# A change to a kernel

A Trainium2 kernel in Tile. Each change is traced through the code before it is run; then its result is given, and at the end why.

## The inputs

From the reference program:

~~~python
D_MODEL = 1024
BATCH = 1
SEQ = 512
DEPTH = 2
GRID_W = 64
N_MIXERS = 4
GROUP_WIDTH = D_MODEL // N_MIXERS
HEAD_DIM = 64
Q_BLOCK = 128
EPS = 1e-6
NA_HEADS = GROUP_WIDTH // HEAD_DIM
NA_WIN_ROWS = 8
NA_WIN_COLS = 16
DIFF_HEADS = GROUP_WIDTH // HEAD_DIM
DIFF_QK_DIM = HEAD_DIM // 2
DIFF_V_DIM = HEAD_DIM
GQA_HEADS = GROUP_WIDTH // HEAD_DIM
GQA_KV_HEADS = GQA_HEADS // 2
ROPE_THETA = 10000.0
MLA_HEADS = GROUP_WIDTH // HEAD_DIM
MLA_Q_LORA = GROUP_WIDTH
MLA_KV_LORA = GROUP_WIDTH // 2
MLA_NOPE_DIM = HEAD_DIM
MLA_ROPE_DIM = HEAD_DIM // 2
MLA_V_DIM = HEAD_DIM
D_FF = -(-8 * D_MODEL // (3 * 256)) * 256
IN_SIZES = (
    NA_HEADS * HEAD_DIM, NA_HEADS * HEAD_DIM, NA_HEADS * HEAD_DIM,
    DIFF_HEADS * 2 * DIFF_QK_DIM, DIFF_HEADS * 2 * DIFF_QK_DIM, DIFF_HEADS * DIFF_V_DIM,
    GQA_HEADS * HEAD_DIM, GQA_KV_HEADS * HEAD_DIM, GQA_KV_HEADS * HEAD_DIM,
    MLA_Q_LORA, MLA_KV_LORA, MLA_ROPE_DIM,
)
IN_WIDTH = sum(IN_SIZES)
def setup_inputs(seed: int = 0) -> dict:
    key = jax.random.key(seed)
    ks = jax.random.split(key, 21)
    def normal(k, shape, scale):
        return scale * jax.random.normal(k, shape, jnp.float32)
    def gain(k, shape):
        return 1.0 + normal(k, shape, 0.05)
    return {
        "x": normal(ks[0], (BATCH, SEQ, D_MODEL), 1.0),
        "pre_mix_norm": gain(ks[1], (DEPTH, D_MODEL)),
        "w_in": normal(ks[2], (DEPTH, D_MODEL, IN_WIDTH), D_MODEL ** -0.5),
        "na_rel_bias": normal(ks[3], (DEPTH, NA_HEADS, 2 * NA_WIN_ROWS - 1, 2 * NA_WIN_COLS - 1), 0.1),
        "diff_lambda_q1": normal(ks[4], (DEPTH, DIFF_QK_DIM), 0.1),
        "diff_lambda_k1": normal(ks[5], (DEPTH, DIFF_QK_DIM), 0.1),
        "diff_lambda_q2": normal(ks[6], (DEPTH, DIFF_QK_DIM), 0.1),
        "diff_lambda_k2": normal(ks[7], (DEPTH, DIFF_QK_DIM), 0.1),
        "diff_subln": gain(ks[8], (DEPTH, DIFF_V_DIM)),
        "gqa_q_norm": gain(ks[9], (DEPTH, HEAD_DIM)),
        "gqa_k_norm": gain(ks[10], (DEPTH, HEAD_DIM)),
        "mla_q_norm": gain(ks[11], (DEPTH, MLA_Q_LORA)),
        "mla_kv_norm": gain(ks[12], (DEPTH, MLA_KV_LORA)),
        "mla_w_uq": normal(ks[13], (DEPTH, MLA_Q_LORA, MLA_HEADS * (MLA_NOPE_DIM + MLA_ROPE_DIM)), MLA_Q_LORA ** -0.5),
        "mla_w_ukv": normal(ks[14], (DEPTH, MLA_KV_LORA, MLA_HEADS * (MLA_NOPE_DIM + MLA_V_DIM)), MLA_KV_LORA ** -0.5),
        "w_o": normal(ks[15], (DEPTH, MIX_WIDTH, D_MODEL), MIX_WIDTH ** -0.5),
        "post_mix_norm": gain(ks[16], (DEPTH, D_MODEL)),
        "pre_ffn_norm": gain(ks[17], (DEPTH, D_MODEL)),
        "ffn_w_gate_up": normal(ks[18], (DEPTH, D_MODEL, 2 * D_FF), D_MODEL ** -0.5),
        "ffn_w_down": normal(ks[19], (DEPTH, D_FF, D_MODEL), D_FF ** -0.5),
        "post_ffn_norm": gain(ks[20], (DEPTH, D_MODEL)),
    }
def setup_inputs(seed=0):
    import zlib
    import numpy as np
    out = dict(_drawn_inputs(seed))
    spreads = {}
    factors = {'na_rel_bias': 3.024,
     'diff_lambda_q2': 15.057,
     'gqa_q_norm': 8.0,
     'gqa_k_norm': 8.0,
     'mla_q_norm': 7.344,
     'mla_kv_norm': 4.343,
     'diff_lambda_q1': 2.822}
    for name, (base, spread) in spreads.items():
        noise = np.random.default_rng([zlib.crc32(name.encode()), seed]).standard_normal(out[name].shape)
        drawn = base * np.exp(spread * noise) if base else spread * noise
        out[name] = __import__('jax').numpy.asarray(drawn.astype(out[name].dtype))
    for name, factor in factors.items():
        out[name] = (out[name] * factor).astype(out[name].dtype)
    return out
~~~

## The kernel

This version passes the check below.

~~~python
import math
from contextlib import ExitStack
import concourse.bass as bass
import concourse.tile as tile
from concourse import mybir
from concourse.masks import make_identity
from concourse._compat import with_exitstack
F32 = mybir.dt.float32
F32R = mybir.dt.float32r
AF = mybir.ActivationFunctionType
ALU = mybir.AluOpType
AX = mybir.AxisListType
P = 128
S = 512
D = 1024
DEPTH = 2
EPS = 1e-6
NT = S // P
ND = D // P
NF = 2816 // P
CH = 1024
ATTN_SCALE = 64 ** -0.5
DIFF_SCALE = 32 ** -0.5
MLA_SCALE = 96 ** -0.5
@with_exitstack
def encoder_kernel(
    ctx: ExitStack,
    tc: tile.TileContext,
    x, win_f, win_v, win_g, win_m, wuq, wukv, wo, wgu, wdn, nrm, natab, alibi,
    gqw, mlw, subw, lamv, cosg, sing, cosk, sink, cosq, sinq, out,
):
    nc = tc.nc
    V, A, G, PE, SP = nc.vector, nc.scalar, nc.gpsimd, nc.tensor, nc.sync
    const = ctx.enter_context(tc.tile_pool(name="const", bufs=1))
    wp = ctx.enter_context(tc.tile_pool(name="wp", bufs=1))
    gp = ctx.enter_context(tc.tile_pool(name="gp", bufs=1))
    sm = ctx.enter_context(tc.tile_pool(name="sm", bufs=1))
    ps = ctx.enter_context(tc.tile_pool(name="ps", bufs=1, space=bass.MemoryType.PSUM))
    PSB = {"mm": 2, "sc": 3, "tp": 2, "av": 1}
    def bank(tag):
        return ps.tile([P, 512], F32, name=f"ps_{tag}", tag=tag, bufs=PSB[tag])
    def small(n, tag, bufs=8):
        return sm.tile([P, n], F32, name=tag, tag=tag, bufs=bufs)
    ident = const.tile([P, P], F32, name="ident")
    make_identity(nc, ident)
    mhalf = const.tile([P, 8], F32, name="mhalf")
    V.memset(mhalf, -0.5)
    bones = const.tile([P, 2], F32, name="bones")
    V.memset(bones, 0.0)
    V.memset(bones[0:64, 0:1], 1.0)
    V.memset(bones[64:128, 1:2], 1.0)
    cosg_t = const.tile([P, NT, 64], F32, name="cosg_t")
    sing_t = const.tile([P, NT, 64], F32, name="sing_t")
    cosk_t = const.tile([P, NT, 32], F32, name="cosk_t")
    sink_t = const.tile([P, NT, 32], F32, name="sink_t")
    xs = gp.tile([P, NT, D], F32, name="xs")
    for t in range(NT):
        SP.dma_start(xs[:, t, :], x[:, t, :])
    def load_norm(l, j):
        w = gp.tile([P, D], F32, name="nw", tag="nw", bufs=1)
        SP.dma_start(w, nrm[l, j])
        return w
    wcnt = [0]
    def load_w(src, n, lo_eng="v"):
        raw = wp.tile([P, CH], F32, name="raw", tag="raw", bufs=3)
        hi = wp.tile([P, CH], F32R, name="whi", tag="whi", bufs=4)
        lo = wp.tile([P, CH], F32R, name="wlo", tag="wlo", bufs=4)
        SP.dma_start(raw[:, :n], src)
        A.activation(hi[:, :n], raw[:, :n], AF.Copy)
        e = G if lo_eng == "g" else V
        e.tensor_tensor(lo[:, :n], raw[:, :n], hi[:, :n].bitcast(F32), ALU.subtract)
        return hi, lo
    def rstd_from(ss, n, inv):
        r = small(n, "rs")
        V.tensor_scalar(r, ss, inv, EPS, ALU.mult, ALU.add)
        o = small(n, "rstd")
        G.tensor_tensor(o, r, mhalf[:, :n], ALU.pow)
        return o
    def split(dst_hi, dst_lo, src, scale=None):
        if scale is None:
            A.activation(dst_hi, src, AF.Copy)
            V.tensor_tensor(dst_lo, src, dst_hi.bitcast(F32), ALU.subtract)
        else:
            A.activation(dst_hi, src, AF.Copy if isinstance(scale, float) else AF.Identity, scale=scale)
            V.scalar_tensor_tensor(dst_lo, src, scale, dst_hi.bitcast(F32), ALU.mult, ALU.subtract)
    def mm3(o, lh, ll, rh, rl, start, stop):
        PE.matmul(o, lh, rh, start=start, stop=False)
        PE.matmul(o, ll, rh, start=False, stop=False)
        PE.matmul(o, lh, rl, start=False, stop=stop)
    def prenorm_tile(t, w, hT_h, hT_l, wk):
        ss = small(1, "ss")
        junk = wk.tile([P, D], F32, name="junk", tag="junk", bufs=1)
        A.activation(junk, xs[:, t, :], AF.Square, accum_out=ss)
        r = rstd_from(ss, 1, 1.0 / D)
        xn = wk.tile([P, D], F32, name="xn", tag="xn", bufs=1)
        V.scalar_tensor_tensor(xn, xs[:, t, :], r, w, ALU.mult, ALU.mult)
        for g in range(2):
            tp = bank("tp")
            for j in range(4):
                d = 4 * g + j
                PE.transpose(tp[:, j * P:(j + 1) * P], xn[:, d * P:(d + 1) * P], ident)
            tv = tp.rearrange("p (j q) -> p j q", j=4)
            split(hT_h[:, 4 * g:4 * g + 4, t * P:(t + 1) * P],
                  hT_l[:, 4 * g:4 * g + 4, t * P:(t + 1) * P], tv)
    def postnorm_tile(t, halves, w, tmp):
        ss = small(2, "ss2")
        for h in range(2):
            junk = tmp()
            A.activation(junk, halves[h], AF.Square, accum_out=ss[:, h:h + 1])
        st = small(1, "sst")
        V.tensor_tensor(st, ss[:, 0:1], ss[:, 1:2], ALU.add)
        r = rstd_from(st, 1, 1.0 / D)
        for h in range(2):
            sl = slice(h * 512, (h + 1) * 512)
            u = tmp()
            V.scalar_tensor_tensor(u, halves[h], r, w[:, sl], ALU.mult, ALU.mult)
            V.tensor_tensor(xs[:, t, sl], xs[:, t, sl], u, ALU.add)
    def new_hT():
        h = gp.tile([P, ND, S], F32R, name="hT_h", tag="hT_h")
        lo = gp.tile([P, ND, S], F32R, name="hT_l", tag="hT_l")
        return h, lo
    SP.dma_start(cosg_t, cosg)
    SP.dma_start(sing_t, sing)
    SP.dma_start(cosk_t, cosk)
    SP.dma_start(sink_t, sink)
    def mixers(l, hT_h, hT_l, ap):
        done = set()
        def stk():
            return ap.tile([P, S], F32R, name="stk", tag="stk", bufs=14)
        def tmp():
            return ap.tile([P, S], F32, name="tmp", tag="tmp", bufs=2)
        def new_mix():
            return ap.tile([P, S], F32, name="mix", tag="mix", bufs=ND)
        def new_p():
            return ap.tile([P, S], F32, name="p", tag="p", bufs=8)
        def new_v():
            return ap.tile([P, NT, P], F32R, name="v", tag="v", bufs=8)
        def new_tab():
            return ap.tile([P, CH], F32, name="tab", tag="tab", bufs=2)
        def proj_feat(src):
            hi, lo = load_w(src, 1024, "g")
            o = bank("mm")
            for d in range(ND):
                sl = slice(d * P, (d + 1) * P)
                mm3(o, hi[:, sl], lo[:, sl], hT_h[:, d, :], hT_l[:, d, :], d == 0, d == ND - 1)
                if d % 2 == 1:
                    yield 1.3
            return o
        def load_tok(src, n):
            return [load_w(src[c], 2 * n, "g") for c in range(4)]
        def proj_tok(ws, n, t):
            o = bank("mm")
            for d in range(ND):
                hi, lo = ws[d // 2]
                sl = slice((d % 2) * n, (d % 2) * n + n)
                tt = slice(t * P, (t + 1) * P)
                mm3(o[:, :n], hT_h[:, d, tt], hT_l[:, d, tt], hi[:, sl], lo[:, sl], d == 0, d == ND - 1)
                if d % 2 == 1:
                    yield 1.3
            return o
        def hl(src, scale=None):
            h, lo = stk(), stk()
            split(h, lo, src, scale)
            return h, lo
        def cp(dst, src):
            SP.dma_start(dst.bitcast(F32), src.bitcast(F32))
        def put_v(tiles, t, src):
            for j, vt in enumerate(tiles):
                s_ = src[:, j * 64:(j + 1) * 64]
                A.activation(vt[:, t, 0:64], s_, AF.Copy)
                V.tensor_tensor(vt[:, t, 64:128], s_, vt[:, t, 0:64].bitcast(F32), ALU.subtract)
        def pair_q(o, scale):
            h, lo = hl(o, scale)
            qa, qb = stk(), stk()
            cp(qa[0:64, :], h[0:64, :])
            cp(qa[64:128, :], lo[0:64, :])
            cp(qb[0:64, :], h[64:128, :])
            cp(qb[64:128, :], lo[64:128, :])
            return qa, qb
        def pair_k(o):
            h, lo = hl(o)
            res = []
            for b in range(2):
                kh, kl = stk(), stk()
                for c in range(2):
                    cp(kh[c * 64:c * 64 + 64, :], h[b * 64:b * 64 + 64, :])
                    cp(kl[c * 64:c * 64 + 64, :], lo[b * 64:b * 64 + 64, :])
                res.append((kh, kl))
            return res
        lambda_init = 0.8 - 0.6 * math.exp(-0.3 * l)
        lv = tmp()
        SP.dma_start(lv[:, 0:P], lamv[l])
        lm = small(64, "lm", 1)
        V.tensor_tensor(lm[:, 0:32], lv[:, 0:32], lv[:, 32:64], ALU.mult)
        V.tensor_tensor(lm[:, 32:64], lv[:, 64:96], lv[:, 96:128], ALU.mult)
        ls = small(2, "ls", 1)
        V.tensor_reduce(ls, lm.rearrange("p (a b) -> p a b", a=2), AX.X, ALU.add)
        le = small(2, "le", 1)
        A.activation(le, ls, AF.Exp)
        nlam = small(1, "nlam", 1)
        V.tensor_tensor(nlam, le[:, 1:2], le[:, 0:1], ALU.subtract)
        V.tensor_scalar(nlam, nlam, -lambda_init, None, ALU.add)
        sw = small(1, "sw", 1)
        SP.dma_start(sw, subw[l])
        V.tensor_scalar(sw, sw, 1.0 - lambda_init, None, ALU.mult)
        gw = ap.tile([P, P], F32, name="gw", tag="gw", bufs=1)
        SP.dma_start(gw, gqw[l])
        mw = small(3, "mw", 1)
        SP.dma_start(mw, mlw[l])
        vts = [None] * ND * 2
        Q = {}
        K = {}
        def proj_stream():
            def diff_stacks(pr):
                o = yield from proj_feat(win_f[l, 2 * pr])
                h, lo = hl(o, DIFF_SCALE)
                qs = []
                for j in range(4):
                    q = stk()
                    for c, s_ in enumerate((h, h, lo, lo)):
                        cp(q[32 * c:32 * c + 32, :], s_[32 * j:32 * j + 32, :])
                    qs.append(q)
                o = yield from proj_feat(win_f[l, 2 * pr + 1])
                h, lo = hl(o)
                ks = []
                for j in range(4):
                    k = stk()
                    for c, s_ in enumerate((h, lo, h, lo)):
                        cp(k[32 * c:32 * c + 32, :], s_[32 * j:32 * j + 32, :])
                    ks.append(k)
                for hh in range(2):
                    Q["df", 2 * pr + hh] = qs[2 * hh:2 * hh + 2]
                    K["df", 2 * pr + hh] = ks[2 * hh:2 * hh + 2]
                done.add(f"df{pr}")
            yield from diff_stacks(0)
            ws = load_tok(win_v[l], 512)
            for j in range(8):
                vts[j] = new_v()
            for t in range(NT):
                o = yield from proj_tok(ws, 512, t)
                put_v(vts[0:8], t, o)
            done.add("v")
            yield from diff_stacks(1)
            for pr in range(2):
                o = yield from proj_feat(win_f[l, 4 + 2 * pr])
                qs = pair_q(o, ATTN_SCALE)
                o = yield from proj_feat(win_f[l, 5 + 2 * pr])
                ks = pair_k(o)
                for hh in range(2):
                    Q["na", 2 * pr + hh] = qs[hh]
                    K["na", 2 * pr + hh] = ks[hh]
                done.add(f"na{pr}")
            ws = load_tok(win_m[l], 416)
            kr = tmp().rearrange("p (t c) -> p t c", t=NT)
            G.memset(kr[:, :, 0:64], 0.0)
            cn = [new_mix().rearrange("p (t c) -> p t c", t=NT) for _ in range(3)]
            for t in range(NT):
                o = yield from proj_tok(ws, 416, t)
                jk = tmp()
                ss = small(2, "mss")
                A.activation(jk[:, 0:256], o[:, 0:256], AF.Square, accum_out=ss[:, 0:1])
                A.activation(jk[:, 256:384], o[:, 256:384], AF.Square, accum_out=ss[:, 1:2])
                V.tensor_scalar(ss[:, 0:1], ss[:, 0:1], 0.5, None, ALU.mult)
                r = rstd_from(ss, 2, 1.0 / 128)
                for j in range(3):
                    V.tensor_scalar(cn[j][:, t, :], o[:, j * P:(j + 1) * P], r[:, j // 2:j // 2 + 1], None, ALU.mult)
                ks_ = small(32, "kst", 2)
                V.tensor_tensor(kr[:, t, 64:96], o[:, 384:416], cosk_t[:, t, :], ALU.mult)
                V.tensor_tensor(ks_[:, 0:16], o[:, 400:416], sink_t[:, t, 0:16], ALU.mult)
                V.tensor_tensor(ks_[:, 16:32], o[:, 384:400], sink_t[:, t, 16:32], ALU.mult)
                V.tensor_tensor(kr[:, t, 64:96], kr[:, t, 64:96], ks_, ALU.add)
            cT = []
            for j in range(3):
                tp = bank("tp")
                for t in range(NT):
                    PE.transpose(tp[:, t * P:(t + 1) * P], cn[j][:, t, :], ident)
                h, lo = stk(), stk()
                split(h, lo, tp, mw[:, j:j + 1])
                cT.append((h, lo))
                yield 0.5
            tp = bank("tp")
            for t in range(NT):
                PE.transpose(tp[0:96, t * P:(t + 1) * P], kr[:, t, 0:96], ident)
            krs = stk()
            split(krs[64:96, :], krs[96:128, :], tp[64:96, :])
            uh, ul = load_w(wuq[l], 1024, "g")
            kh_, kl_ = load_w(wukv[l], 512, "g")
            yield 0.5
            def proj_q(m):
                o = bank("mm")
                for j in range(2):
                    sl = slice((j * 4 + m) * P, (j * 4 + m + 1) * P)
                    mm3(o, uh[:, sl], ul[:, sl], cT[j][0], cT[j][1], j == 0, j == 1)
                return o
            co, si = new_mix(), new_mix()
            SP.dma_start(co, cosq)
            SP.dma_start(si, sinq)
            o1 = proj_q(2)
            o2 = proj_q(3)
            V.scalar_tensor_tensor(co, o1, MLA_SCALE, co, ALU.mult, ALU.mult)
            V.scalar_tensor_tensor(si, o2, MLA_SCALE, si, ALU.mult, ALU.mult)
            V.tensor_tensor(co, co, si, ALU.add)
            yield 2.6
            qr = hl(co)
            for j in range(4):
                vts[12 + j] = new_v()
            for t in range(NT):
                o = bank("mm")
                tt = slice(t * P, (t + 1) * P)
                mm3(o[:, :256], cT[2][0][:, tt], cT[2][1][:, tt], kh_[:, 256:512], kl_[:, 256:512], True, True)
                put_v(vts[12:16], t, o)
                yield 0.35
            for pr in range(2):
                qn = hl(proj_q(pr), MLA_SCALE)
                o = bank("mm")
                sl = slice(pr * P, (pr + 1) * P)
                mm3(o, kh_[:, sl], kl_[:, sl], cT[2][0], cT[2][1], True, True)
                kn = hl(o)
                for hh in range(2):
                    b = slice(64 * hh, 64 * hh + 64)
                    b2 = slice(64 * pr + 32 * hh, 64 * pr + 32 * hh + 32)
                    s4 = [stk() for _ in range(4)]
                    for i in range(2):
                        cp(s4[i][0:64, :], qn[i][b, :])
                        cp(s4[i][64:96, :], qr[i][b2, :])
                        cp(s4[2 + i][0:64, :], kn[i][b, :])
                        cp(s4[2 + i][64:96, :], krs[64 + 32 * i:96 + 32 * i, :])
                    Q["ml", 2 * pr + hh] = s4[0:2]
                    K["ml", 2 * pr + hh] = s4[2:4]
                done.add(f"ml{pr}")
                yield 2.0
            ws = load_tok(win_g[l], 512)
            for j in range(2):
                vts[8 + j] = new_v()
            qk = [new_mix().rearrange("p (t c) -> p t c", t=NT) for _ in range(3)]
            for t in range(NT):
                o = yield from proj_tok(ws, 512, t)
                jk = tmp()
                A.activation(jk[:, 0:384], o[:, 0:384], AF.Square)
                ss = small(6, "gss")
                V.tensor_reduce(ss, jk[:, 0:384].rearrange("p (a b) -> p a b", a=6), AX.X, ALU.add)
                r = rstd_from(ss, 6, 1.0 / 64)
                nf = tmp()[:, 0:384]
                n = nf.rearrange("p (a b) -> p a b", a=6)
                V.tensor_tensor(n, o[:, 0:384].rearrange("p (a b) -> p a b", a=6),
                                r.rearrange("p (a b) -> p a b", b=1).broadcast_to([P, 6, 64]), ALU.mult)
                put_v(vts[8:10], t, o[:, 384:512])
                for a, b, c in ((0, 4, 0), (4, 6, 64)):
                    wb = gw[:, c:c + 64].rearrange("p (a b) -> p a b", a=1).broadcast_to([P, b - a, 64])
                    G.tensor_tensor(n[:, a:b, :], n[:, a:b, :], wb, ALU.mult)
                for j in range(3):
                    cb = cosg_t[:, t, :].rearrange("p (a b) -> p a b", a=1).broadcast_to([P, 2, 64])
                    G.tensor_tensor(qk[j][:, t, :].rearrange("p (a b) -> p a b", a=2), n[:, 2 * j:2 * j + 2, :], cb, ALU.mult)
                rt = tmp()[:, 0:384].rearrange("p (a b) -> p a b", a=6)
                for a in range(2):
                    for b in range(2):
                        d0 = a * 32 + b * 16
                        s0 = a * 32 + (1 - b) * 16
                        sb_ = sing_t[:, t, d0:d0 + 16].rearrange("p (a b) -> p a b", a=1).broadcast_to([P, 6, 16])
                        V.tensor_tensor(rt[:, :, d0:d0 + 16], n[:, :, s0:s0 + 16], sb_, ALU.mult)
                for j in range(3):
                    dst = qk[j][:, t, :].rearrange("p (a b) -> p a b", a=2)
                    V.tensor_tensor(dst, dst, rt[:, 2 * j:2 * j + 2, :], ALU.add)
            def tposed(j):
                tp = bank("tp")
                for t in range(NT):
                    PE.transpose(tp[:, t * P:(t + 1) * P], qk[j][:, t, :], ident)
                return tp
            ks = pair_k(tposed(2))
            yield 0.5
            for pr in range(2):
                qs = pair_q(tposed(pr), ATTN_SCALE)
                for hh in range(2):
                    Q["gq", 2 * pr + hh] = qs[hh]
                    K["gq", 2 * pr + hh] = ks[pr]
                done.add(f"gq{pr}")
                yield 0.5
        stream = proj_stream()
        def pump(us):
            while us > 0:
                try:
                    us -= next(stream)
                except StopIteration:
                    return
        def need(key):
            while key not in done:
                next(stream)
        def softmax_raw(o, bias, dst):
            if bias is None:
                nm = small(1, "nm")
                V.tensor_reduce(nm, o, AX.X, ALU.max, negate=True)
                src = o
            else:
                src = ap.tile([P, S], F32, name="s", tag="s", bufs=2)
                mx = small(1, "mx")
                V.tensor_tensor_reduce(src, o, bias, 1.0, -3.0e38, ALU.add, ALU.max, accum_out=mx)
                nm = small(1, "nm")
                V.tensor_scalar(nm, mx, -1.0, None, ALU.mult)
            den = small(1, "den")
            A.activation(dst, src, AF.Exp, bias=nm, accum_out=den)
            r = small(1, "rden")
            V.reciprocal(r, den)
            return r
        def soft_step(hd, qt):
            kind, i = hd["key"]
            q, k = Q[hd["key"]], K[hd["key"]]
            tt = slice(qt * P, (qt + 1) * P)
            p1 = new_p()
            hd["p"].append(p1)
            if kind == "df":
                p2 = ap.tile([P, S], F32, name="p2", tag="p2", bufs=1)
                rs = []
                for s_, p in ((0, p1), (1, p2)):
                    o = bank("sc")
                    PE.matmul(o, q[s_][:, tt], k[s_], start=True, stop=True)
                    rs.append(softmax_raw(o, hd["tab"][:, 384 - P * qt:896 - P * qt], p))
                lr = small(1, "lr")
                V.tensor_tensor(lr, rs[1], nlam, ALU.mult)
                G.tensor_scalar(p2, p2, lr, 1.0, ALU.mult, ALU.mult)
                V.scalar_tensor_tensor(p1, p1, rs[0], p2, ALU.mult, ALU.add)
                return
            o = bank("sc")
            b = None
            if kind == "ml":
                mm3(o, q[0][0:96, tt], q[1][0:96, tt], k[0][0:96, :], k[1][0:96, :], True, True)
            else:
                PE.matmul(o, q[:, tt], k[0], start=True, stop=False)
                PE.matmul(o, q[:, tt], k[1], start=False, stop=True)
                if kind == "na":
                    b = hd["tab"][:, (7 - 2 * qt) * 64:(7 - 2 * qt) * 64 + S]
            r = softmax_raw(o, b, p1)
            G.tensor_scalar(p1, p1, r, 1.0, ALU.mult, ALU.mult)
        def tp_step(hd, kt):
            tp = bank("tp")
            for qt in range(NT):
                PE.transpose(tp[:, qt * P:(qt + 1) * P], hd["p"][qt][:, kt * P:(kt + 1) * P], ident)
            ph = ap.tile([P, S], F32R, name="pTh", tag="pTh", bufs=2)
            pl = ap.tile([P, S], F32R, name="pTl", tag="pTl", bufs=2)
            split(ph, pl, tp)
            hd["pT"].append((ph, pl))
        def av_step(hd, kt):
            if kt == 0:
                hd["av"] = bank("av")
            ph, pl = hd["pT"][kt]
            PE.matmul(hd["av"], hd["v"][:, kt, :], ph, start=(kt == 0), stop=False)
            PE.matmul(hd["av"], hd["v"][:, kt, :], pl, start=False, stop=(kt == NT - 1))
        def fin_step(hd):
            up = ap.tile([64, S], F32, name="avu", tag="avu", bufs=1)
            A.activation(up, hd["av"][64:128, :], AF.Copy)
            hf = hd["half"] * 64
            V.tensor_tensor(mix[hd["e"]][hf:hf + 64, :], hd["av"][0:64, :], up, ALU.add)
            if hd["key"][0] == "df" and hd["half"] == 1:
                subln(mix[hd["e"]])
        def subln(m):
            sq = tmp()
            A.activation(sq, m, AF.Square)
            o = bank("tp")
            for qt in range(NT):
                PE.matmul(o[:, 2 * qt:2 * qt + 2], sq[:, qt * P:(qt + 1) * P], bones, start=True, stop=True)
            r = rstd_from(o[:, 0:8], 8, 1.0 / 64)
            rv = tmp()
            V.tensor_copy(rv.rearrange("p (a d) -> p a d", a=8),
                          r.rearrange("p (a b) -> p a b", b=1).broadcast_to([P, 8, 64]))
            o2 = bank("tp")
            for qt in range(NT):
                PE.transpose(o2[:, qt * P:(qt + 1) * P], rv[:, qt * P:(qt + 1) * P], ident)
            V.scalar_tensor_tensor(m, m, sw, o2, ALU.mult, ALU.mult)
        heads = []
        for kind, e0, v0, rate in (("df", 2, 4, 2.0), ("na", 0, 0, 1.6), ("ml", 6, 12, 1.3), ("gq", 4, 8, 0)):
            for i in range(4):
                heads.append(dict(key=(kind, i), e=e0 + i // 2, half=i % 2, p=[], pT=[], rate=rate,
                                  vi=v0 + (i // 2 if kind == "gq" else i)))
        mix = [None] * ND
        prev = prev2 = None
        for hd in heads + [None, None]:
            if hd is not None:
                kind, i = hd["key"]
                need(f"{kind}{i // 2}")
                if hd["half"] == 0:
                    mix[hd["e"]] = new_mix()
                if kind in ("df", "na"):
                    hd["tab"] = new_tab()
                    if kind == "df":
                        SP.dma_start(hd["tab"][:, :896], alibi[i])
                    else:
                        SP.dma_start(hd["tab"], natab[l, i])
            if prev is not None and prev["key"] == ("df", 0):
                need("v")
            for i in range(NT):
                if hd is not None:
                    soft_step(hd, i)
                if prev2 is not None and i == 0:
                    av_step(prev2, NT - 1)
                    fin_step(prev2)
                if prev is not None:
                    if i == 0:
                        prev["v"] = vts[prev["vi"]]
                    tp_step(prev, i)
                    if i > 0:
                        av_step(prev, i - 1)
                if hd is not None:
                    pump(5.0 if prev is None else hd["rate"])
            prev2, prev = prev, hd
        return mix, new_p
    E_ORDER = [2, 3, 0, 1, 6, 7, 4, 5]
    def out_proj(l, mix, tmp):
        w = load_norm(l, 1)
        mh, ml = new_hT()
        for e in E_ORDER:
            A.activation(mh[:, e, :], mix[e], AF.Copy)
            G.tensor_tensor(ml[:, e, :], mix[e], mh[:, e, :].bitcast(F32), ALU.subtract)
        y0 = [tmp() for _ in range(NT)]
        for h in range(2):
            ws = [load_w(wo[l, h, c], 1024) for c in range(4)]
            for t in range(NT):
                o = bank("mm")
                tt = slice(t * P, (t + 1) * P)
                for i, e in enumerate(E_ORDER):
                    hi, lo = ws[i // 2]
                    sl = slice((i % 2) * 512, (i % 2) * 512 + 512)
                    mm3(o, mh[:, e, tt], ml[:, e, tt], hi[:, sl], lo[:, sl], i == 0, i == ND - 1)
                if h == 0:
                    A.activation(y0[t], o, AF.Copy)
                else:
                    postnorm_tile(t, [y0[t], o], w, tmp)
    def ffn(l, fp):
        w = load_norm(l, 2)
        hT_h, hT_l = new_hT()
        for t in range(NT):
            prenorm_tile(t, w, hT_h, hT_l, fp)
        ah = fp.tile([P, NF, S], F32R, name="ah", tag="ah", bufs=1)
        al = fp.tile([P, NF, S], F32R, name="al", tag="al", bufs=1)
        for f in range(NF):
            o2 = []
            for j, tag in ((0, "mm"), (1, "sc")):
                hi, lo = load_w(wgu[l, f, j], 1024)
                o = bank(tag)
                for d in range(ND):
                    sl = slice(d * P, (d + 1) * P)
                    mm3(o, hi[:, sl], lo[:, sl], hT_h[:, d, :], hT_l[:, d, :], d == 0, d == ND - 1)
                o2.append(o)
            sg = fp.tile([P, S], F32, name="sg", tag="sg", bufs=2)
            A.activation(sg, o2[0], AF.Silu)
            V.tensor_tensor(sg, sg, o2[1], ALU.mult)
            A.activation(ah[:, f, :], sg, AF.Copy)
            G.tensor_tensor(al[:, f, :], sg, ah[:, f, :].bitcast(F32), ALU.subtract)
        w = load_norm(l, 3)
        acc = [[bank("tp"), bank("tp")], [bank("av"), bank("sc")], [bank("sc"), bank("sc")], [bank("mm"), bank("mm")]]
        LAST = 4
        def dn(f, t, wt):
            hi, lo = wt
            tt = slice(t * P, (t + 1) * P)
            for h in range(2):
                sl = slice(h * 512, (h + 1) * 512)
                mm3(acc[t][h], ah[:, f, tt], al[:, f, tt], hi[:, sl], lo[:, sl], f == 0, f == NF - 1)
        for f in range(NF - LAST):
            wt = load_w(wdn[l, f], 1024)
            for t in range(NT):
                dn(f, t, wt)
        wts = [load_w(wdn[l, f], 1024) for f in range(NF - LAST, NF)]
        for t in range(NT):
            for i in range(LAST):
                dn(NF - LAST + i, t, wts[i])
            postnorm_tile(t, acc[t], w, lambda: fp.tile([P, S], F32, name="pu", tag="pu", bufs=2))
            if l == DEPTH - 1:
                SP.dma_start(out[t * P:(t + 1) * P, :], xs[:, t, :])
    for l in range(DEPTH):
        with tc.tile_pool(name=f"pn{l}", bufs=1) as pn:
            w = load_norm(l, 0)
            hT_h, hT_l = new_hT()
            for t in range(NT):
                prenorm_tile(t, w, hT_h, hT_l, pn)
        with tc.tile_pool(name=f"ap{l}", bufs=1) as ap:
            mix, tmp = mixers(l, hT_h, hT_l, ap)
            out_proj(l, mix, tmp)
        with tc.tile_pool(name=f"fp{l}", bufs=1) as fp:
            ffn(l, fp)
_INS = ["x", "win_f", "win_v", "win_g", "win_m", "wuq", "wukv", "wo", "wgu", "wdn", "nrm", "natab", "alibi",
        "gqw", "mlw", "subw", "lamv", "cosg", "sing", "cosk", "sink", "cosq", "sinq"]
_OUTS = [((512, 1024), "float32")]
def _rope_tables(pos, d):
    import numpy as np
    inv = (np.float32(10000.0) ** (-np.arange(0, d, 2, dtype=np.float32) / np.float32(d))).astype(np.float32)
    ang = pos.astype(np.float32)[:, None] * inv[None, :]
    c, s = np.cos(ang), np.sin(ang)
    return np.concatenate([c, c], 1), np.concatenate([-s, s], 1)
def _layout(inp):
    import numpy as np
    a = {k: np.asarray(v) for k, v in inp.items()}
    r = {}
    r["x"] = a["x"].reshape(NT, P, D).transpose(1, 0, 2)
    wi = a["w_in"].reshape(DEPTH, ND, P, 2464)
    def feat(c0):
        return wi[:, :, :, c0:c0 + P].transpose(0, 2, 1, 3).reshape(DEPTH, P, ND * P)
    def tok(cols):
        w = wi[:, :, :, cols]
        n = w.shape[-1]
        return w.reshape(DEPTH, 4, 2, P, n).transpose(0, 1, 3, 2, 4).reshape(DEPTH, 4, P, 2 * n)
    r["win_f"] = np.stack([feat(c) for c in (768, 1024, 896, 1152, 0, 256, 128, 384)], 1)
    r["win_v"] = tok(np.r_[512:768, 1280:1536])
    r["win_g"] = tok(np.r_[1536:2048])
    r["win_m"] = tok(np.r_[2048:2464])
    cols = [h * 96 + np.arange(64) for h in range(4)]
    cols += [h * 96 + 64 + np.arange(32) for h in range(4)]
    cols += [h * 96 + 64 + np.r_[16:32, 0:16] for h in range(4)]
    r["wuq"] = a["mla_w_uq"][:, :, np.concatenate(cols)].reshape(DEPTH, 2, P, 512).transpose(0, 2, 1, 3).reshape(DEPTH, P, 1024)
    cols = [h * 128 + np.arange(64) for h in range(4)] + [h * 128 + 64 + np.arange(64) for h in range(4)]
    r["wukv"] = a["mla_w_ukv"][:, :, np.concatenate(cols)]
    order = [2, 3, 0, 1, 6, 7, 4, 5]
    w = a["w_o"].reshape(DEPTH, ND, P, 2, 512)[:, order]
    r["wo"] = w.reshape(DEPTH, 4, 2, P, 2, 512).transpose(0, 4, 1, 3, 2, 5).reshape(DEPTH, 2, 4, P, 1024)
    w = a["ffn_w_gate_up"].reshape(DEPTH, ND, P, 2, NF, P)
    r["wgu"] = w.transpose(0, 4, 3, 2, 1, 5).reshape(DEPTH, NF, 2, P, ND * P)
    r["wdn"] = a["ffn_w_down"].reshape(DEPTH, NF, P, D)
    n = np.stack([a["pre_mix_norm"], a["post_mix_norm"], a["pre_ffn_norm"], a["post_ffn_norm"]], 1)
    r["nrm"] = np.broadcast_to(n[:, :, None, :], (DEPTH, 4, P, D))
    rb = a["na_rel_bias"]
    c = np.arange(64)
    c2 = np.arange(64)
    st = np.clip(c - 8, 0, 48)[:, None]
    inw = (c2[None, :] >= st) & (c2[None, :] < st + 16)
    idx = np.where(inw, c2[None, :] - c[:, None] + 15, 31)
    rbp = np.concatenate([rb, np.full(rb.shape[:-1] + (1,), -1.0e30, np.float32)], -1)
    t = rbp[:, :, :, idx].transpose(0, 1, 3, 2, 4).reshape(DEPTH, 4, 64, 960)
    nt = np.zeros((DEPTH, 4, P, 1024), np.float32)
    nt[:, :, :64, :960] = t
    nt[:, :, 64:, 64:] = t
    r["natab"] = nt
    j = np.arange(896)[None, :] - 384
    dist = np.abs(np.arange(P)[:, None] - j).astype(np.float32)
    slopes = np.asarray([2.0 ** (-8.0 * (i + 1) / 4) for i in range(4)], np.float32)
    r["alibi"] = -slopes[:, None, None] * dist[None]
    g = np.concatenate([a["gqa_q_norm"], a["gqa_k_norm"]], 1)
    r["gqw"] = np.broadcast_to(g[:, None, :], (DEPTH, P, P))
    r["mlw"] = np.concatenate([a["mla_q_norm"].reshape(DEPTH, 2, P), a["mla_kv_norm"][:, None]], 1).transpose(0, 2, 1)
    r["subw"] = np.tile(a["diff_subln"], (1, 2))[:, :, None]
    lv = np.concatenate([a["diff_lambda_q1"], a["diff_lambda_k1"], a["diff_lambda_q2"], a["diff_lambda_k2"]], 1)
    r["lamv"] = np.broadcast_to(lv[:, None, :], (DEPTH, P, P))
    pos = np.arange(S)
    cr, sr = _rope_tables(pos // 64, 32)
    cc, sc = _rope_tables(pos % 64, 32)
    tk = lambda v: v.reshape(NT, P, -1).transpose(1, 0, 2)
    r["cosg"] = tk(np.concatenate([cr, cc], 1))
    r["sing"] = tk(np.concatenate([sr, sc], 1))
    cp_, sp_ = _rope_tables(pos, 32)
    r["cosk"], r["sink"] = tk(cp_), tk(sp_)
    r["cosq"], r["sinq"] = np.tile(cp_.T, (4, 1)), np.tile(sp_.T, (4, 1))
    return r
def kernel(**inputs):
    import numpy as _np
    import concourse.bacc as _bacc
    import concourse.tile as _tile
    from concourse import mybir as _mybir
    from concourse.bass_utils import run_bass_kernel_spmd as _run
    laid = _layout(inputs)
    nc = _bacc.Bacc("TRN2", target_bir_lowering=False, num_devices=1)
    arrays, args = {}, []
    for name in _INS:
        a = _np.ascontiguousarray(laid[name], dtype=_np.float32)
        arrays[f"in_{name}_dram"] = a
        args.append(nc.dram_tensor(f"in_{name}_dram", a.shape, _mybir.dt.from_np(a.dtype), kind="ExternalInput").ap())
    for i, (shape, dtype) in enumerate(_OUTS):
        dt = _mybir.dt.from_np(_np.dtype(dtype))
        args.append(nc.dram_tensor(f"out_{i}_dram", shape, dt, kind="ExternalOutput").ap())
    with _tile.TileContext(nc) as tc:
        encoder_kernel(tc, *args)
    r = _run(nc, [arrays], core_ids=[0])
    return r.results[0]["out_0_dram"].reshape(1, 512, 1024)
~~~

## The check

Each version is built for the chip and then run in the instruction-level simulator with its race detector on. The run must end, and the outputs must be finite and agree with the reference within bounds. A version can fail by a data race, a semaphore race, a deadlock, NaN or inf, wrong values, a read of memory that it has not written, or a refusal by the build. The simulator fills memory that was never written with NaN and refuses most reads of bytes that still belong to an earlier tile. Tile gives a tile its slot at its first write; tiles of one tag take their slots in the order in which the code first writes them, while other ready work may be reordered; a deadlock over slots is found when the kernel is built.

## Change 1, to the kernel above

~~~diff
--- before.py
+++ after.py
@@ -56,13 +56,12 @@
     xs = gp.tile([P, NT, D], F32, name="xs")
     for t in range(NT):
         SP.dma_start(xs[:, t, :], x[:, t, :])
-    def load_norm(l, j):
-        w = gp.tile([P, D], F32, name="nw", tag="nw", bufs=1)
+    def load_norm(l, j, w):
         SP.dma_start(w, nrm[l, j])
         return w
     wcnt = [0]
     def load_w(src, n, lo_eng="v"):
-        raw = wp.tile([P, CH], F32, name="raw", tag="raw", bufs=3)
+        raw = wp.tile([P, CH], F32, name="raw", tag="raw", bufs=2)
         hi = wp.tile([P, CH], F32R, name="whi", tag="whi", bufs=4)
         lo = wp.tile([P, CH], F32R, name="wlo", tag="wlo", bufs=4)
         SP.dma_start(raw[:, :n], src)
@@ -126,7 +125,7 @@
     def mixers(l, hT_h, hT_l, ap):
         done = set()
         def stk():
-            return ap.tile([P, S], F32R, name="stk", tag="stk", bufs=14)
+            return ap.tile([P, S], F32R, name="stk", tag="stk", bufs=18)
         def tmp():
             return ap.tile([P, S], F32, name="tmp", tag="tmp", bufs=2)
         def new_mix():
@@ -232,7 +231,6 @@
                     Q["df", 2 * pr + hh] = qs[2 * hh:2 * hh + 2]
                     K["df", 2 * pr + hh] = ks[2 * hh:2 * hh + 2]
                 done.add(f"df{pr}")
-            yield from diff_stacks(0)
             ws = load_tok(win_v[l], 512)
             for j in range(8):
                 vts[j] = new_v()
@@ -240,16 +238,8 @@
                 o = yield from proj_tok(ws, 512, t)
                 put_v(vts[0:8], t, o)
             done.add("v")
+            yield from diff_stacks(0)
             yield from diff_stacks(1)
-            for pr in range(2):
-                o = yield from proj_feat(win_f[l, 4 + 2 * pr])
-                qs = pair_q(o, ATTN_SCALE)
-                o = yield from proj_feat(win_f[l, 5 + 2 * pr])
-                ks = pair_k(o)
-                for hh in range(2):
-                    Q["na", 2 * pr + hh] = qs[hh]
-                    K["na", 2 * pr + hh] = ks[hh]
-                done.add(f"na{pr}")
             ws = load_tok(win_m[l], 416)
             kr = tmp().rearrange("p (t c) -> p t c", t=NT)
             G.memset(kr[:, :, 0:64], 0.0)
@@ -269,6 +259,15 @@
                 V.tensor_tensor(ks_[:, 0:16], o[:, 400:416], sink_t[:, t, 0:16], ALU.mult)
                 V.tensor_tensor(ks_[:, 16:32], o[:, 384:400], sink_t[:, t, 16:32], ALU.mult)
                 V.tensor_tensor(kr[:, t, 64:96], kr[:, t, 64:96], ks_, ALU.add)
+            for pr in range(2):
+                o = yield from proj_feat(win_f[l, 4 + 2 * pr])
+                qs = pair_q(o, ATTN_SCALE)
+                o = yield from proj_feat(win_f[l, 5 + 2 * pr])
+                ks = pair_k(o)
+                for hh in range(2):
+                    Q["na", 2 * pr + hh] = qs[hh]
+                    K["na", 2 * pr + hh] = ks[hh]
+                done.add(f"na{pr}")
             cT = []
             for j in range(3):
                 tp = bank("tp")
@@ -310,29 +309,33 @@
                 mm3(o[:, :256], cT[2][0][:, tt], cT[2][1][:, tt], kh_[:, 256:512], kl_[:, 256:512], True, True)
                 put_v(vts[12:16], t, o)
                 yield 0.35
-            for pr in range(2):
-                qn = hl(proj_q(pr), MLA_SCALE)
+            def ml_pair(pr):
+                st = [[stk() for _ in range(4)] for _ in range(2)]
+                o = proj_q(pr)
+                for hh in range(2):
+                    split(st[hh][0][0:64, :], st[hh][1][0:64, :], o[64 * hh:64 * hh + 64, :], MLA_SCALE)
+                yield 1.3
                 o = bank("mm")
                 sl = slice(pr * P, (pr + 1) * P)
                 mm3(o, kh_[:, sl], kl_[:, sl], cT[2][0], cT[2][1], True, True)
-                kn = hl(o)
                 for hh in range(2):
-                    b = slice(64 * hh, 64 * hh + 64)
+                    split(st[hh][2][0:64, :], st[hh][3][0:64, :], o[64 * hh:64 * hh + 64, :])
                     b2 = slice(64 * pr + 32 * hh, 64 * pr + 32 * hh + 32)
-                    s4 = [stk() for _ in range(4)]
                     for i in range(2):
-                        cp(s4[i][0:64, :], qn[i][b, :])
-                        cp(s4[i][64:96, :], qr[i][b2, :])
-                        cp(s4[2 + i][0:64, :], kn[i][b, :])
-                        cp(s4[2 + i][64:96, :], krs[64 + 32 * i:96 + 32 * i, :])
-                    Q["ml", 2 * pr + hh] = s4[0:2]
-                    K["ml", 2 * pr + hh] = s4[2:4]
+                        cp(st[hh][i][64:96, :], qr[i][b2, :])
+                        cp(st[hh][2 + i][64:96, :], krs[64 + 32 * i:96 + 32 * i, :])
+                    Q["ml", 2 * pr + hh] = st[hh][0:2]
+                    K["ml", 2 * pr + hh] = st[hh][2:4]
                 done.add(f"ml{pr}")
-                yield 2.0
+                yield 0.65
+            yield from ml_pair(0)
+            while ("na", 3) not in done:
+                yield None
             ws = load_tok(win_g[l], 512)
             for j in range(2):
                 vts[8 + j] = new_v()
-            qk = [new_mix().rearrange("p (t c) -> p t c", t=NT) for _ in range(3)]
+            qa_, qb_ = new_tab(), new_tab()
+            qk = [v_.rearrange("p (t c) -> p t c", t=NT) for v_ in (qa_[:, 0:S], qa_[:, S:2 * S], qb_[:, 0:S])]
             for t in range(NT):
                 o = yield from proj_tok(ws, 512, t)
                 jk = tmp()
@@ -361,6 +364,7 @@
                 for j in range(3):
                     dst = qk[j][:, t, :].rearrange("p (a b) -> p a b", a=2)
                     V.tensor_tensor(dst, dst, rt[:, 2 * j:2 * j + 2, :], ALU.add)
+            yield from ml_pair(1)
             def tposed(j):
                 tp = bank("tp")
                 for t in range(NT):
@@ -378,10 +382,10 @@
         stream = proj_stream()
         def pump(us):
             while us > 0:
-                try:
-                    us -= next(stream)
-                except StopIteration:
+                c = next(stream, None)
+                if c is None:
                     return
+                us -= c
         def need(key):
             while key not in done:
                 next(stream)
@@ -475,6 +479,7 @@
         for hd in heads + [None, None]:
             if hd is not None:
                 kind, i = hd["key"]
+                done.add(hd["key"])
                 need(f"{kind}{i // 2}")
                 if hd["half"] == 0:
                     mix[hd["e"]] = new_mix()
@@ -484,8 +489,6 @@
                         SP.dma_start(hd["tab"][:, :896], alibi[i])
                     else:
                         SP.dma_start(hd["tab"], natab[l, i])
-            if prev is not None and prev["key"] == ("df", 0):
-                need("v")
             for i in range(NT):
                 if hd is not None:
                     soft_step(hd, i)
@@ -501,10 +504,10 @@
                 if hd is not None:
                     pump(5.0 if prev is None else hd["rate"])
             prev2, prev = prev, hd
-        return mix, new_p
+        return mix, new_p, new_tab()
     E_ORDER = [2, 3, 0, 1, 6, 7, 4, 5]
-    def out_proj(l, mix, tmp):
-        w = load_norm(l, 1)
+    def out_proj(l, mix, tmp, w):
+        w = load_norm(l, 1, w)
         mh, ml = new_hT()
         for e in E_ORDER:
             A.activation(mh[:, e, :], mix[e], AF.Copy)
@@ -524,33 +527,48 @@
                 else:
                     postnorm_tile(t, [y0[t], o], w, tmp)
     def ffn(l, fp):
-        w = load_norm(l, 2)
+        w = load_norm(l, 2, fp.tile([P, D], F32, name="nw", tag="nw", bufs=1))
         hT_h, hT_l = new_hT()
         for t in range(NT):
             prenorm_tile(t, w, hT_h, hT_l, fp)
         ah = fp.tile([P, NF, S], F32R, name="ah", tag="ah", bufs=1)
         al = fp.tile([P, NF, S], F32R, name="al", tag="al", bufs=1)
+        def gu_mm(o, wt, c0, c1):
+            hi, lo = wt
+            for d in range(ND):
+                sl = slice(d * P, (d + 1) * P)
+                mm3(o[:, c0:c1], hi[:, sl], lo[:, sl], hT_h[:, d, c0:c1], hT_l[:, d, c0:c1], d == 0, d == ND - 1)
+        first = []
+        for f in range(2):
+            for j, tag in ((0, "mm"), (1, "sc")):
+                wt = load_w(wgu[l, f, j], 1024)
+                o = bank(tag)
+                gu_mm(o, wt, 0, 256)
+                first.append((o, wt))
+        for o, wt in first:
+            gu_mm(o, wt, 256, 512)
         for f in range(NF):
-            o2 = []
-            for j, tag in ((0, "mm"), (1, "sc")):
-                hi, lo = load_w(wgu[l, f, j], 1024)
-                o = bank(tag)
-                for d in range(ND):
-                    sl = slice(d * P, (d + 1) * P)
-                    mm3(o, hi[:, sl], lo[:, sl], hT_h[:, d, :], hT_l[:, d, :], d == 0, d == ND - 1)
-                o2.append(o)
+            if f < 2:
+                o2 = [first[2 * f][0], first[2 * f + 1][0]]
+            else:
+                o2 = []
+                for j, tag in ((0, "mm"), (1, "sc")):
+                    wt = load_w(wgu[l, f, j], 1024)
+                    o = bank(tag)
+                    gu_mm(o, wt, 0, S)
+                    o2.append(o)
             sg = fp.tile([P, S], F32, name="sg", tag="sg", bufs=2)
             A.activation(sg, o2[0], AF.Silu)
             V.tensor_tensor(sg, sg, o2[1], ALU.mult)
             A.activation(ah[:, f, :], sg, AF.Copy)
             G.tensor_tensor(al[:, f, :], sg, ah[:, f, :].bitcast(F32), ALU.subtract)
-        w = load_norm(l, 3)
+        w = load_norm(l, 3, fp.tile([P, D], F32, name="nw", tag="nw", bufs=1))
         acc = [[bank("tp"), bank("tp")], [bank("av"), bank("sc")], [bank("sc"), bank("sc")], [bank("mm"), bank("mm")]]
         LAST = 4
-        def dn(f, t, wt):
+        def dn(f, t, wt, hs=(0, 1)):
             hi, lo = wt
             tt = slice(t * P, (t + 1) * P)
-            for h in range(2):
+            for h in hs:
                 sl = slice(h * 512, (h + 1) * 512)
                 mm3(acc[t][h], ah[:, f, tt], al[:, f, tt], hi[:, sl], lo[:, sl], f == 0, f == NF - 1)
         for f in range(NF - LAST):
@@ -559,20 +577,21 @@
                 dn(f, t, wt)
         wts = [load_w(wdn[l, f], 1024) for f in range(NF - LAST, NF)]
         for t in range(NT):
-            for i in range(LAST):
-                dn(NF - LAST + i, t, wts[i])
+            for h in range(2):
+                for i in range(LAST):
+                    dn(NF - LAST + i, t, wts[i], (h,))
             postnorm_tile(t, acc[t], w, lambda: fp.tile([P, S], F32, name="pu", tag="pu", bufs=2))
             if l == DEPTH - 1:
                 SP.dma_start(out[t * P:(t + 1) * P, :], xs[:, t, :])
     for l in range(DEPTH):
         with tc.tile_pool(name=f"pn{l}", bufs=1) as pn:
-            w = load_norm(l, 0)
+            w = load_norm(l, 0, pn.tile([P, D], F32, name="nw", tag="nw", bufs=1))
             hT_h, hT_l = new_hT()
             for t in range(NT):
                 prenorm_tile(t, w, hT_h, hT_l, pn)
         with tc.tile_pool(name=f"ap{l}", bufs=1) as ap:
-            mix, tmp = mixers(l, hT_h, hT_l, ap)
-            out_proj(l, mix, tmp)
+            mix, tmp, w = mixers(l, hT_h, hT_l, ap)
+            out_proj(l, mix, tmp, w)
         with tc.tile_pool(name=f"fp{l}", bufs=1) as fp:
             ffn(l, fp)
 _INS = ["x", "win_f", "win_v", "win_g", "win_m", "wuq", "wukv", "wo", "wgu", "wdn", "nrm", "natab", "alibi",
~~~

### Trace

**Step 1. The hunks, in order.**
- `load_norm` takes `w` from the caller; gp tag "nw" (4 KiB) goes.
- `raw` bufs 3 to 2; `whi` and `wlo` stay at 4.
- `stk` bufs 14 to 18.
- `proj_stream`: the v projection moves before `diff_stacks(0)`, and the na projections move after the win_m loop.
- MLA pairs become the generator `ml_pair`. Pair 0 is followed by `while ("na", 3) not in done: yield None`. Then come `load_tok(win_g[l], 512)`, `qk` in tag "tab" instead of "mix", and the token loop. `ml_pair(1)` comes only after that loop.
- `pump` stops on None; `done.add(hd["key"])` is added; `need("v")` is removed.
- `mixers` also returns `new_tab()`, used as the norm weight of `out_proj`.
- `ffn`: two column halves for f = 0, 1, "nw" in fp, and the last down-projection blocks split by h. The first norm weight is in pn.

**Step 2. Space.** In the mixer phase `stk` grows by 4 × 2048 = 8192 bytes. `raw` shrinks by 4096 and gp "nw" by 4096. The net change is 0 bytes against a version that builds, so the sum is unchanged. The fp pool holds 45056 + 45056 + 4096 (sg) + 4096 (pu) + 4096 (junk) + 4096 (xn) + 4096 (nw) = 110592 bytes. The ap pool holds 36864 + 4096 + 16384 + 16384 + 16384 + 8192 + 4096 + 2048 + 4096 + 4096 + 2048 + 512 = 115200. Both fit if the old layout fitted.

**Step 3. Python control flow.** Does `need` spin on None? `need("na1")` and `need("ml0")` are satisfied before the `yield None` loop. `need("ml1")` runs with hd = ("ml", 2), when ("na", 3) is already in `done`. The tuple keys do not collide with strings such as "na0". It terminates.

**Step 4. Where the stream stands.** After `need("df0")` the stream rests at the first yield of `diff_stacks(1)`. Head df0 pumps 5.0 four times, 4 yields each, reaching yield 17 (win_m, t = 2). Heads df1 and df2 take 8 yields each, reaching 25 and 33. Df3 finishes na pair 1 (yield 40) and two cT tiles. Head na0, i = 0: third cT, `krs`, both `load_w` calls, co/si. At i = 1: `qr`, four value tiles, and the first part of `ml_pair(0)`. At i = 2: `ml0` is done, then None. Head na3, i = 0, resumes with `load_tok(win_g[l], 512)`.

**Step 5. Does `stk` lock at 18?** After the df heads, na holds 12 (3 per head) and cT 6, making 18. `krs` needs a nineteenth. Head na0's four `soft_step` calls free `qa` and its two k tiles. They need sc banks, a tab and p slots. Those p slots come from df2, whose last `tp_step` precedes the cT work. That gives 3 slots, for `krs` and the two of `qr`. `ml_pair(0)` then wants 8 while cT, `krs` and `qr` keep 9. Heads na1, na2 and na3 return 9 and depend on no ml tile. Meanwhile `o` of `proj_q(0)` keeps one mm bank, which no na head uses. The count closes at 17.

**Step 6. tmp and mix.** `kr` now lives across the na projections and leaves one tmp slot. `sq` in `subln` is finished before `rv` is first written, so one slot serves them in turn. For mix: cn 3, mix[2], mix[3], co and si make 7 of 8, and cn is released by the cT transposes.

**Step 7. The weight slots: who still holds `whi` when win_g is loaded?** `uh, ul = load_w(wuq[l], 1024, "g")` and `kh_, kl_ = load_w(wukv[l], 512, "g")` take two of the four slots in each of `whi` and `wlo`. `proj_q(m)` reads `uh` and `ul`. `ml_pair(pr)` reads them with m = pr, and reads `kh_[:, sl]` and `kl_[:, sl]` too. The last reads of all four tiles are therefore in `ml_pair(1)`. In the old order both pairs preceded `load_tok(win_g[l], 512)`, so nothing was held there.

Now `load_tok` asks for ws[0] to ws[3], four more `whi` and four more `wlo`. Six are wanted and four exist. ws[0] and ws[1] take the two free slots. ws[2] needs a release from `uh`, `kh_`, ws[0] or ws[1].

**Step 8. Can ws[0] or ws[1] be released first?** `proj_tok(ws, 512, t)` uses `ws[d // 2]` for d = 0..7, at every t = 0..3. The last read of ws[0] is at t = 3. For t = 0, d = 0..3 run on ws[0] and ws[1], and d = 4 needs ws[2]. The bank of t = 0 cannot finish, so it cannot be evacuated. At t = 1 the second mm bank can be opened by the same d = 0..3, and it also stops. At t = 2 a third bank is needed while "mm" has 2, so its first write never happens. ws[0] and ws[1] stay live.

**Step 9. Can `ml_pair(1)` be scheduled early to free `uh` and `kh_`?** Its `proj_q(1)` writes `bank("mm")`. Tiles of a tag are first written in code order, and the four banks of the win_g loop come earlier in that tag. The bank for t = 2 waits for t = 0 to be evacuated, so the bank of `proj_q(1)` cannot be reached. `kh_` is read after a still later mm bank. The cycle is: ws[2] waits for `uh` or `kh_`; these wait for `ml_pair(1)`; that waits for mm banks behind t = 0; t = 0 waits for ws[2]. `stk` at 18 does not enter it, and no engine timing breaks it.

**Step 10. Remaining places.**
- `split` from `o[64:128]` in PSUM into `[0:64, :]` has one PSUM input and one SBUF input. The Trainium skill's PSUM page allows one PSUM tensor input for a VectorE instruction.
- `qa_` takes na2's tab slot and `qb_` takes na3's, both free after those soft steps.
- In `ffn`, `gu_mm(o, wt, 256, 512)` restarts in a bank whose first half is complete. By the same page `first_mm` clears bits and not data, so columns 0..255 survive. Its four weights fill `whi` exactly and are released without needing a fifth.
- The h order in `dn` keeps f = 0 first and NF − 1 last for each bank.
- Removing `need("v")` is covered, because v now precedes df0.

**Step 11. Weighing.** Space, `stk`, tmp, mix and the split accumulations close. The six-into-four demand on `whi`/`wlo` is certain on every schedule and already arises in layer 0. The forecast is a deadlock over slots, found while the kernel is built, before any value is computed.

Verdict before the run: it deadlocks (chance of passing: 4 in 100).

### Result

The version deadlocked.

~~~text
DeadlockException: Deadlock detected!
Tile hT_h_3358 (needed by I-3360, InstActivation from kernel.py::513) is waiting for a slot of tag 'hT_h' (without tag= or offset=, a tile's tag is its name) of pool 'gp' (bufs=1); all of that tag's slots are held by hT_h_99.
Tile whi_2162 (needed by I-2165, InstActivation from kernel.py::68) is waiting for a slot of tag 'whi' (without tag= or offset=, a tile's tag is its name) of pool 'wp' (bufs=4); all of that tag's slots are held by whi_1688, whi_1694, whi_2150, whi_2156.
Tile raw_3380 (needed by I-3383, InstDMACopy from kernel.py::67) is waiting for a slot of tag 'raw' (without tag= or offset=, a tile's tag is its name) of pool 'wp' (bufs=2); all of that tag's slots are held by raw_2161, raw_2167.
Tile ps_mm_2384 (needed by I-2385, InstMatmult from kernel.py::86) is waiting for a slot of tag 'mm' of pool 'ps' (bufs=2); all of that tag's slots are held by ps_mm_2177, ps_mm_2280.
If the tiles on a line above must be live at the same time, raise bufs= for their tag or give some of them another tag.
  line 684, in kernel: with _tile.TileContext(nc) as tc:
~~~

## Trying a fix

Steps 7 to 9 found it: whi_1688 and whi_1694 are `uh` and `kh_`, whi_2150 and whi_2156 ws[0] and ws[1]; whi_2162 is ws[2]. ps_mm_2177 and ps_mm_2280 block ps_mm_2384. Running `ml_pair(1)` before `load_tok(win_g[l], 512)` releases both weights without more space.

~~~diff
--- before.py
+++ after.py
@@ -332,4 +332,5 @@
             while ("na", 3) not in done:
                 yield None
+            yield from ml_pair(1)
             ws = load_tok(win_g[l], 512)
             for j in range(2):
@@ -365,5 +366,4 @@
                     dst = qk[j][:, t, :].rearrange("p (a b) -> p a b", a=2)
                     V.tensor_tensor(dst, dst, rt[:, 2 * j:2 * j + 2, :], ALU.add)
-            yield from ml_pair(1)
             def tposed(j):
                 tp = bank("tp")
~~~

The last reads of `uh` and `kh_` now precede the win_g loads, so all four `whi` and `lo` slots come free. The order within `stk` is unchanged. Pair 0 and the shared tiles hold 17 of 18; `proj_q(1)` then releases four `cT` tiles for the four query tiles, and `cT[2]` and `qr` release enough for the keys. The split gate and up banks in `ffn` remain an untested risk, but their counts close. Chance of passing: 85 in 100.

The patched version passed the check.

The run confirms that the build finds an order and the values agree; the patched version was not run on a chip. It tested all hunks together, so it proves none alone. The patch cures the fault: the last reads of both weights move ahead of the win_g loads. It gives up the place of pair 1 after the token loop, but keeps the wait for ("na", 3). Loading wuq and wukv again after the token loop, before a late `ml_pair(1)`, is another possible repair; it was not run.

## Why change 1 failed

A tile keeps its slot until its last reader has run, and tiles of one tag are first written in code order. A late reader that needs a PSUM bank behind a loop whose unfinished tiles hold all of that tag's slots therefore cannot release what that loop waits for. That tiles of one tag take their slots in code order comes from the check's statement on slots and order. In the passing kernel both MLA pairs stood before `load_tok(win_g[l], 512)`, so wuq and wukv were finished there.

On a chip. The build stops while the instructions are being ordered, so no program exists and nothing reaches a chip.

The trace in hindsight. Steps 7 to 9 decided it, and the message lists the holders that they name.

Step 6 counts 7 of 8 mix slots, and that holds. Head na0 has already called `mix[hd["e"]] = new_mix()` for mix[0], but a tile takes its slot at its first write, and mix[0] is first written in the `fin_step` of na0, after co and si.

The first message names neither `stk`, "tab" nor "mix" as a waiting tag. Step 3 is borne out: it names `hT_h_3358`, a tile made after `mixers` returned, so the Python loops ended. The values in step 10 were not computed in the failing version; the patched version keeps those lines, and its outputs agree with the reference.

To carry over. When a consumer is moved past another weight load, count the tiles of that tag whose last read now comes later, add what the new loop needs at once, and compare with `bufs`. If the sum is larger, check whether anything that the late reader needs, here a PSUM bank, queues behind that loop.
